# A change to a kernel

A Trainium2 kernel in Tile. Each change is traced through the code before it is run; then its result is given, and at the end why.

## The reference

~~~python
import jax, jax.numpy as jnp
from jax import lax
import numpy as np
D_MODEL = 2048
BATCH = 1
SEQ = 1024
DEPTH = 1
DEC_BATCH = 1
DEC_SEQ = 256
PAST_LEN = 128
HEAD_DIM = 128
N_HEADS_A = 8
N_KV_A = 2
N_HEADS_B = 8
D_A = N_HEADS_A * HEAD_DIM
D_KV_A = N_KV_A * HEAD_DIM
D_B = N_HEADS_B * HEAD_DIM
D_MIX = D_A + D_B
D_IN = D_A + 2 * D_KV_A + D_A + 4 * D_B
N_META = 16
GRID_W = 64
WIN_R_MAX = 8
WIN_C = 16
Q_BLOCK = 128
ROPE_THETA = 10000.0
EPS = 1e-6
kernel_name = "hymba_gqa_natten_encoder"
def rms_norm(x, w):
    xf = x.astype(jnp.float32)
    y = xf * lax.rsqrt(jnp.mean(xf * xf, axis=-1, keepdims=True) + EPS)
    return (y * w.astype(jnp.float32)).astype(x.dtype)
def split_points():
    sizes = [D_A, D_KV_A, D_KV_A, D_A, D_B, D_B, D_B, D_B]
    pts, acc = [], 0
    for s in sizes[:-1]:
        acc += s
        pts.append(acc)
    return pts
def axial_rope_tables(n_tok):
    t = jnp.arange(n_tok, dtype=jnp.int32)
    row = jnp.concatenate([jnp.full((N_META,), -1, jnp.int32), t // GRID_W]).astype(jnp.float32)
    col = jnp.concatenate([jnp.arange(N_META, dtype=jnp.int32), t % GRID_W]).astype(jnp.float32)
    half = HEAD_DIM // 2
    inv_freq = ROPE_THETA ** (-jnp.arange(0, half, 2, dtype=jnp.float32) / half)
    ang_r = row[:, None] * inv_freq[None, :]
    ang_c = col[:, None] * inv_freq[None, :]
    return (jnp.cos(ang_r), jnp.sin(ang_r), jnp.cos(ang_c), jnp.sin(ang_c))
def _rotate(x, cos, sin):
    x1, x2 = jnp.split(x, 2, axis=-1)
    c = cos[None, :, None, :]
    s = sin[None, :, None, :]
    return jnp.concatenate([x1 * c - x2 * s, x1 * s + x2 * c], axis=-1)
def apply_axial_rope(x, tabs):
    cr, sr, cc, sc = tabs
    xr, xc = jnp.split(x.astype(jnp.float32), 2, axis=-1)
    return jnp.concatenate([_rotate(xr, cr, sr), _rotate(xc, cc, sc)], axis=-1).astype(x.dtype)
def global_gqa(q, k, v):
    B, N = q.shape[0], q.shape[1]
    G = N_HEADS_A // N_KV_A
    scale = HEAD_DIM ** -0.5
    def attend(qb):
        L = qb.shape[1]
        qg = qb.reshape(B, L, N_KV_A, G, HEAD_DIM)
        s = jnp.einsum('blkgd,bskd->bkgls', qg, k).astype(jnp.float32) * scale
        p = jax.nn.softmax(s, axis=-1).astype(v.dtype)
        o = jnp.einsum('bkgls,bskd->blkgd', p, v)
        return o.reshape(B, L, D_A)
    o_meta = attend(q[:, :N_META])
    S = N - N_META
    nb = S // Q_BLOCK
    q_blocks = q[:, N_META:].reshape(B, nb, Q_BLOCK, N_HEADS_A, HEAD_DIM).transpose(1, 0, 2, 3, 4)
    o_real = lax.map(attend, q_blocks)
    o_real = o_real.transpose(1, 0, 2, 3).reshape(B, S, D_A)
    return jnp.concatenate([o_meta, o_real], axis=1)
def neighbourhood_tables(n_tok):
    rows = n_tok // GRID_W
    kr = min(WIN_R_MAX, rows)
    t = jnp.arange(n_tok, dtype=jnp.int32)
    r = t // GRID_W
    c = t % GRID_W
    r0 = jnp.clip(r - kr // 2, 0, rows - kr)
    c0 = jnp.clip(c - WIN_C // 2, 0, GRID_W - WIN_C)
    kr_idx = r0[:, None] + jnp.arange(kr, dtype=jnp.int32)[None, :]
    kc_idx = c0[:, None] + jnp.arange(WIN_C, dtype=jnp.int32)[None, :]
    key_idx = (kr_idx[:, :, None] * GRID_W + kc_idx[:, None, :]).reshape(n_tok, kr * WIN_C)
    off_r = kr_idx - r[:, None] + (WIN_R_MAX - 1)
    off_c = kc_idx - c[:, None] + (WIN_C - 1)
    bias_idx = (off_r[:, :, None] * (2 * WIN_C - 1) + off_c[:, None, :]).reshape(n_tok, kr * WIN_C)
    return key_idx, bias_idx
def neighbourhood_attention(q, k, v, rpb):
    B, N, H, Dh = q.shape
    S = N - N_META
    key_idx, bias_idx = neighbourhood_tables(S)
    W = key_idx.shape[1]
    rpb_flat = rpb.reshape(H, -1).astype(jnp.float32)
    scale = Dh ** -0.5
    qm, km, vm = q[:, :N_META], k[:, :N_META], v[:, :N_META]
    kx, vx = k[:, N_META:], v[:, N_META:]
    sm = jnp.einsum('bqhd,bkhd->bhqk', qm, km).astype(jnp.float32) * scale
    o_meta = jnp.einsum('bhqk,bkhd->bqhd', jax.nn.softmax(sm, axis=-1).astype(v.dtype), vm)
    def attend(args):
        qb, kidx, bidx = args
        kg = kx[:, kidx]
        vg = vx[:, kidx]
        s_win = jnp.einsum('bqhd,bqwhd->bhqw', qb, kg).astype(jnp.float32) * scale + rpb_flat[:, bidx][None]
        s_meta = jnp.einsum('bqhd,bkhd->bhqk', qb, km).astype(jnp.float32) * scale
        p = jax.nn.softmax(jnp.concatenate([s_meta, s_win], axis=-1), axis=-1).astype(v.dtype)
        return (jnp.einsum('bhqk,bkhd->bqhd', p[..., :N_META], vm)
                + jnp.einsum('bhqw,bqwhd->bqhd', p[..., N_META:], vg))
    nb = S // Q_BLOCK
    q_blocks = q[:, N_META:].reshape(B, nb, Q_BLOCK, H, Dh).transpose(1, 0, 2, 3, 4)
    o_real = lax.map(attend, (q_blocks, key_idx.reshape(nb, Q_BLOCK, W), bias_idx.reshape(nb, Q_BLOCK, W)))
    o_real = o_real.transpose(1, 0, 2, 3, 4).reshape(B, S, H * Dh)
    return jnp.concatenate([o_meta.reshape(B, N_META, H * Dh), o_real], axis=1)
def encoder_layer(h, norm_w, w_in, q_norm_a, k_norm_a, q_norm_b, k_norm_b, rpb, w_out, rope_tabs):
    B, N, _ = h.shape
    u = rms_norm(h, norm_w) @ w_in.astype(h.dtype)
    qa, ka, va, za, qb, kb, vb, zb = jnp.split(u, split_points(), axis=-1)
    qa = apply_axial_rope(rms_norm(qa.reshape(B, N, N_HEADS_A, HEAD_DIM), q_norm_a), rope_tabs)
    ka = apply_axial_rope(rms_norm(ka.reshape(B, N, N_KV_A, HEAD_DIM), k_norm_a), rope_tabs)
    va = va.reshape(B, N, N_KV_A, HEAD_DIM)
    ya = global_gqa(qa, ka, va) * jax.nn.silu(za)
    qb = rms_norm(qb.reshape(B, N, N_HEADS_B, HEAD_DIM), q_norm_b)
    kb = rms_norm(kb.reshape(B, N, N_HEADS_B, HEAD_DIM), k_norm_b)
    vb = vb.reshape(B, N, N_HEADS_B, HEAD_DIM)
    yb = neighbourhood_attention(qb, kb, vb, rpb) * jax.nn.silu(zb)
    y = jnp.concatenate([ya, yb], axis=-1) @ w_out.astype(h.dtype)
    return h + y
def setup_inputs(seed: int = 0) -> dict:
    key = jax.random.key(seed)
    ks = jax.random.split(key, 12)
    f32 = jnp.float32
    return {
        "x_prompt": jax.random.normal(ks[0], (BATCH, SEQ, D_MODEL), f32),
        "x_sample": jax.random.normal(ks[1], (DEC_BATCH, DEC_SEQ, D_MODEL), f32),
        "meta_tokens": jax.random.normal(ks[2], (N_META, D_MODEL), f32),
        "norm_w": 1.0 + 0.02 * jax.random.normal(ks[3], (DEPTH, D_MODEL), f32),
        "w_in": jax.random.normal(ks[4], (DEPTH, D_MODEL, D_IN), f32) * D_MODEL ** -0.5,
        "q_norm_a": 1.0 + 0.02 * jax.random.normal(ks[5], (DEPTH, HEAD_DIM), f32),
        "k_norm_a": 1.0 + 0.02 * jax.random.normal(ks[6], (DEPTH, HEAD_DIM), f32),
        "q_norm_b": 1.0 + 0.02 * jax.random.normal(ks[7], (DEPTH, HEAD_DIM), f32),
        "k_norm_b": 1.0 + 0.02 * jax.random.normal(ks[8], (DEPTH, HEAD_DIM), f32),
        "rpb": 0.1 * jax.random.normal(ks[9], (DEPTH, N_HEADS_B, 2 * WIN_R_MAX - 1, 2 * WIN_C - 1), f32),
        "w_out": jax.random.normal(ks[10], (DEPTH, D_MIX, D_MODEL), f32) * D_MIX ** -0.5,
    }
def reference(x_prompt, x_sample, meta_tokens, norm_w, w_in, q_norm_a, k_norm_a, q_norm_b, k_norm_b, rpb, w_out):
    def encode(x):
        B, S, _ = x.shape
        meta = jnp.broadcast_to(meta_tokens.astype(x.dtype)[None], (B, N_META, D_MODEL))
        h = jnp.concatenate([meta, x], axis=1)
        tabs = axial_rope_tables(S)
        for l in range(DEPTH):
            h = encoder_layer(h, norm_w[l], w_in[l], q_norm_a[l], k_norm_a[l],
                              q_norm_b[l], k_norm_b[l], rpb[l], w_out[l], tabs)
        return h[:, N_META:]
    y_prompt = encode(x_prompt)
    y_sample = encode(x_sample)
    return (y_prompt, y_sample)
_drawn_inputs = setup_inputs
def setup_inputs(seed=0):
    import zlib
    import numpy as np
    out = dict(_drawn_inputs(seed))
    spreads = {}
    factors = {'norm_w': 8.0,
     'q_norm_a': 8.0,
     'k_norm_a': 8.0,
     'q_norm_b': 8.0,
     'k_norm_b': 8.0,
     'rpb': 8.0}
    for name, (base, spread) in spreads.items():
        noise = np.random.default_rng([zlib.crc32(name.encode()), seed]).standard_normal(out[name].shape)
        drawn = base * np.exp(spread * noise) if base else spread * noise
        out[name] = __import__('jax').numpy.asarray(drawn.astype(out[name].dtype))
    for name, factor in factors.items():
        out[name] = (out[name] * factor).astype(out[name].dtype)
    return out
~~~

## The kernel

This version passes the check below. Parts that the changes do not touch are left out, as marked.

~~~python
from contextlib import ExitStack
import numpy as np
import concourse.bacc as bacc
import concourse.bass as bass
import concourse.bass_isa as bass_isa
import concourse.tile as tile
from concourse import mybir
from concourse.bass_utils import run_bass_kernel_spmd
from concourse.masks import make_identity
F32 = mybir.dt.float32
F32R = mybir.dt.float32r
AF = mybir.ActivationFunctionType
# ... lines 13 to 31 left out
NH = 8
# ... lines 33 to 40 left out
WCH = 4
LAG = 6
TH = (NP + NS) // 2
NT = TH // P
# ... lines 45 to 48 left out
class Kern:
    def __init__(self, tc, io):
        self.tc, self.nc, self.io = tc, tc.nc, io
    def split(self, hi, lo, full):
        nc = self.nc
        self.hi = nc.scalar.copy(hi, full).ins
        return nc.vector.tensor_tensor(out=lo, in0=full, in1=hi.bitcast(F32), op=ALU.subtract).ins
# ... lines 56 to 111 left out
    def square_x2(self, kt, rs):
        nc, n = self.nc, T2 // 2
        rb = self.scale2[0]
        for i, r in enumerate(rs):
            c = rb[:, n * i:n * i + n]
            with self.tc.issue_after(self.lasthi):
                nc.scalar.activation(c if kt == 0 else r, r, AF.Square, scale=DM ** -0.5)
            if kt:
                with self.tc.issue_after(self.lastsplit):
# ... lines 121 to 123 left out
    def load_all_x(self):
        nc = self.nc
        for kt in range(KT):
# ... lines 127 to 131 left out
            for h, l in ((ta[:, 0], ta[:, 1]), (tb[:, :NT2], tb[:, NX - NT2:])):
                r, n = l.bitcast(F32), l.shape[1]
                with self.tc.issue_after(self.early):
# ... lines 135 to 150 left out
    def strips(self, jobs, getx):
        nc, tc = self.nc, self.tc
        out = [[pool.tile([P, 512], F32, tag=tag, name="pp") for pool, tag in pools] for _, _, pools in jobs]
        for c in range(KT // WCH):
            ws = []
            for s, _, _ in jobs:
                with tc.high_priority(offset=self.woff):
                    w = self.raw.tile([P, WCH, P], F32, tag="raw", name="wr")
                    single = self.projected == 2 and c == 0 and not self.second
                    for i in range(0, WCH, 1 if single else WCH):
                        e = i + (1 if single else WCH)
                        self.lastw = nc.sync.dma_start(w[:, i:e], self.io["w_in"][s][:, c * WCH + i:c * WCH + e, :]).ins
                    wh = self.w.tile([P, WCH, P], F32R, tag="wh", name="wh")
                    wl = self.w.tile([P, WCH, P], F32R, tag="wl", name="wl")
                    if self.second and s not in AGAIN:
                        nc.sync.dma_start(wl[:].bitcast(F32), self.wld[s][:, c * WCH:(c + 1) * WCH, :])
                        nc.scalar.copy(wh[:], w[:])
                    else:
                        for i in range(0, WCH, 1 if single else WCH):
                            e = i + (1 if single else WCH)
                            self.lastsplit = self.split(wh[:, i:e], wl[:, i:e], w[:, i:e])
                            self.lasthi = self.hi
                ws.append((wh, wl))
                if not self.second and s not in AGAIN:
                    nc.sync.dma_start(self.wld[s][:, c * WCH:(c + 1) * WCH, :], wl[:].bitcast(F32))
            for b in range(len(jobs[0][1])):
                for k in range(WCH):
# ... lines 178 to 180 left out
                    for (wh, wl), ps, (_, blocks, _) in zip(ws, out, jobs):
                        p, n = ps[b], blocks[b][1]
                        nc.tensor.matmul(p[:, :n], wh[:, k, :], xh[:, :n], start=first, stop=False)
                        nc.tensor.matmul(p[:, :n], wh[:, k, :], xl[:, :n], start=False, stop=False)
                        nc.tensor.matmul(p[:, :n], wl[:, k, :], xh[:, :n], start=False, stop=last)
        return out
    def qk_evac(self, ps, o, n, wc, rope, segs, full=None):
# ... lines 188 to 336 left out
        ps = self.sp.tile([P, 2, QB], F32, tag="sp", name="sp")
        ps = ps[:].rearrange("p a b -> p (a b)")
# ... lines 339 to 412 left out
    def bias_table(self, h, name, shape):
        tab = self.tab.tile([P, *shape], F32, tag="bt", name=name)
        with self.tc.issue_after(self.lastw):
# ... lines 416 to 449 left out
    def project(self, *parts):
        if not self.second:
            self.projected += len(parts)
            if self.projected > 18:
                next(self.sums, None)
# ... lines 455 to 457 left out
            if 0 <= kt < KT:
                with self.tc.issue_after(self.lastw):
# ... lines 460 to 465 left out
    def w_sums(self):
# ... lines 467 to 469 left out
        for k in range(8):
            for o in range(0, FH, FB):
# ... lines 472 to 476 left out
                yield
                with self.tc.issue_after(self.lastsplit):
# ... lines 479 to 484 left out
                yield
# ... lines 486 to 590 left out
    def chunk2(self):
# ... lines 592 to 627 left out
            for i in range(2):
                t = self.v.tile([P, 8, P], F32, tag=f"v{i}", name="vw", align_bytes=ALIGN)
                for j in range(2):
                    o = 32 * WIN0[2 * i + j]
                    nc.sync.dma_start(t[:, 4 * j:4 * j + 4, :], self.vn[2 + h][:].rearrange("(t p) d -> p t d", t=4)[o:o + P])
                    v.append(t[:, 4 * j:4 * j + 4, :])
            return v, self.load_vm(2 + h)
        def q_strip(s, h, wc, rope):
            q = self.q.tile([P, 2, NP], F32R, tag="q", name="q", align_bytes=ALIGN)
            nc.sync.dma_start(q[:, :, :C1P].bitcast(F32), self.qd[h][:])
            def evac(ps):
                for p, (o, n) in zip(ps, BL):
                    rp = (ct[:, o:o + n], st[:, o:o + n]) if rope else None
                    self.qk_evac(p, o, n, wc, rp, [(0, n, q[:, 0, C1P + o:C1P + o + n], q[:, 1, C1P + o:C1P + o + n])])
                return q
            return s, BL, evac
        def z_strip(s, h):
            z = self.z.tile([P, NP], F32, tag="z", name="z")
            nc.sync.dma_start(z[:, :C1P], self.zd[h][:, :C1P])
            def evac(ps):
                for p, (o, n) in zip(ps, BL):
                    self.z_evac(p, o, n, [(0, n, z[:, C1P + o:C1P + o + n])])
                return z
            return s, BL, evac
        def qk_late(s, wc, dst):
            def evac(ps):
                for p, (o, n) in zip(ps, BL):
                    self.qk_evac(p, o, n, wc, None, [(0, n, dst[:, o:o + n], None)])
            return s, BL, evac
        def z_late(s, dst):
            def evac(ps):
                for p, (o, n) in zip(ps, BL):
                    zt = self.ev.tile([P, n], F32, tag="ev", name="zt")
                    self.z_evac(p, o, n, [(0, n, zt[:])])
                    nc.sync.dma_start(dst[:, C1P + o:C1P + o + n], zt[:])
            return s, BL, evac
        def k_load(g):
            k = self.k.tile([P, NP + NMETA], F32, tag="k1", name="kfull", align_bytes=ALIGN)
            nc.sync.dma_start(k[:, :C1P], self.kfd[g][:, :C1P])
            nc.sync.dma_start(k[:, C1P:NP], self.k2d[g][:])
            nc.sync.dma_start(k[:, NP:], self.kfd[g][:, C1P:])
            km = self.k.tile([P, 8, NMETA], F32R, tag="km", name="km")[:, :7]
            full = [k[:, NP:].unsqueeze(1).to_broadcast([P, n, NMETA]) for n in (4, 3)]
            nc.scalar.copy(km[:, :4], full[0])
            nc.vector.tensor_tensor(out=km[:, 4:], in0=full[1], in1=km[:, :3].bitcast(F32), op=ALU.subtract)
            return k, km.rearrange("p c m -> p (c m)")
        def q_load(h):
            qf = self.qf.tile([P, NP], F32, tag="qf", name="qfull")
            nc.sync.dma_start(qf[:, :C1P], self.qfd[h][:])
            nc.sync.dma_start(qf[:, C1P:], self.q2d[h][:])
            q = self.q.tile([P, 2, NP], F32R, tag="q", name="q", align_bytes=ALIGN)
            self.split(q[:, 0, :], q[:, 1, :], qf[:])
            return q, qf
        def z_load(h):
            z = self.z.tile([P, NP], F32, tag="z", name="z")
            nc.sync.dma_start(z[:], self.zd[h][:])
            return z
        def strips_of(t):
            return t.rearrange("p (g r) -> p g r", g=4)
        def run_block(h, b, q, z, k, v, tab):
            k, km = k
            v, vm = v
            if tab is not None:
                c = slice(64 * b, 64 * b + 64)
                q, qf = q
                self.attend_strip(q, qf, strips_of(z[:])[:, :, c], k, km, v[b], vm[:], tab, b,
                                  self.yd[1][:, b // 2:NP // P:2, h - 8, 64 * (b % 2):64 * (b % 2) + 64])
                return
            c = slice(QB * b, QB * b + QB)
            keys = [(k[:, 0, o:o + P], k[:, 1, o:o + P]) for o in range(0, NP, P)]
            self.attend(q[:, :, c], z[:, c], keys, km, v, vm[:], self.yd[0][:, 2 * b:2 * b + 2, h, :])
        def run(h, q, z, k, v, tab):
            for b in range(4):
                run_block(h, b, q, z, k, v, tab)
        def local_blocks():
            def load(h):
                k, v = k_load(2 + h), v_windows(h)
                tab, q, z = self.bias_table(h, "bt", (3, 384)), q_load(8 + h), z_load(8 + h)
                return q, z, k, v, tab
            tiles = load(0)
            for h in range(NH):
                for b in range(4):
                    run_block(8 + h, b, *tiles)
                    if b == 3 and h + 1 < NH:
                        tiles = load(h + 1)
                    yield
        pr = self.project
        kw, qw, kwb, qwb = (self.nqkw[:, i:i + 1] for i in (1, 0, 3, 2))
        late = []
        for h in range(NH):
            late += [v_rows_of(VB + h, 2 + h), qk_late(KB + h, kwb, self.k2d[2 + h]), qk_late(QB_ + h, qwb, self.q2d[8 + h]),
                     z_late(ZB + h, self.zd[8 + h])]
        def fill(n):
            for _ in range(min(n, len(late))):
                pr(late.pop(0))
        for g in range(2):
            if g == 0:
                k, _ = pr(k_strip(KA, 0, kw, True), v_rows_of(VA, 0))
            else:
                k, = pr(k_strip(KA + g, g, kw, True))
                pr(v_rows_of(VA + g, g))
            v = v_tiles(g)
            for h in range(4 * g, 4 * g + 4):
                z, = pr(z_strip(ZA + h, h) + (((self.sp, "sp"),) if h == 0 else ()))
                q, = pr(q_strip(QA + h, h, qw, True))
                run(h, q, z, k, v, None)
                fill(FILL)
        self.blocks = local_blocks()
# ... lines 736 to 742 stand in the diff
        cur = self.nc.cur_bb.bb.instructions
        last = {}
        for n, i in enumerate(cur):
            if n >= traced and i.engine in last:
                self.tc.add_manual_dep(i, last[i.engine], mybir.DependencyInfo(
                    mybir.DependencyClass.NoSync, mybir.DependencyReason.DATA), reason="in_order")
            last[i.engine] = i.name
        return len(cur)
    def y_load(self, p, t):
        def half(i, h):
            r = self.yr.tile([P, 8, P], F32, tag="yr", name="yr")
            self.nc.sync.dma_start(r[:], self.yd[i][:, NT * h + t])
            return r[:]
        if p in (1, 2):
            los = [self.w.tile([P, WCH, P], F32R, tag="wl", name="yl") for _ in range(2)]
            for i, l in enumerate(los):
                self.lasty = self.nc.sync.dma_start(l[:].bitcast(F32), self.yd[p - 1][:, t, WCH * i:WCH * i + WCH]).ins
            return los
        return [half(*x) for x in {7: [(0, 0), (0, 1)], 5: [(0, 1), (1, 1)], 6: [(0, 0)], 3: [(1, 0)], 4: [(1, 1)]}[p]]
    def y_operand(self, p, t, r):
        nc = self.nc
        if p in (1, 2):
            his, los, full = [], r, [l[:].bitcast(F32) for l in r]
            for l, f in zip(los, full):
                his.append(self.w.tile([P, WCH, P], F32R, tag="wh", name="yh"))
                self.split(his[-1][:], l[:], f)
            return his, los
        if p == 4:
            v = r[0]
        elif p == 7:
            v = r[0]
            nc.vector.tensor_tensor(out=v, in0=v, in1=r[1], op=ALU.subtract)
        else:
            v = self.ysum[t][:]
            a, b, op = {5: (r[0], r[-1], ALU.add), 6: (v, r[0], ALU.subtract), 3: (r[0], v, ALU.subtract)}[p]
            nc.vector.tensor_tensor(out=v, in0=a, in1=b, op=op)
        his, los = [], []
        for i in range(2):
            his.append(self.w.tile([P, WCH, P], F32R, tag="wh", name="yh"))
            los.append(self.w.tile([P, WCH, P], F32R, tag="wl", name="yl"))
            self.split(his[i][:], los[i][:], v[:, WCH * i:WCH * i + WCH])
        return his, los
    def w_load(self, p, j):
        b, k = divmod(j, 8)
        src = {1: (0, 0), 2: (8, 0), 3: (8, FH)}.get(p)
        r = self.xb.tile([P, FB], F32, tag="xb", name="ww", align_bytes=ALIGN)[:]
        if src is None:
            self.nc.sync.dma_start(r, self.td[p][:, k, FB * b:FB * b + FB])
        else:
            self.nc.sync.dma_start(r, self.io["w_out"][:, src[0] + k, src[1] + FB * b:][:, :FB])
        return r
    def w_operand(self, r):
        w = self.x.tile([P, 2, FB], F32R, tag="xa", name="wm", align_bytes=ALIGN)
        self.split(w[:, 0, :], w[:, 1, :], r)
        return w
    def x_load(self, p, t, b):
        if p not in (2, 7, 3, 4):
            return None
        o = self.ob.tile([P, FB], F32, tag="o", name="o")
        c, h = {2: (0, 0), 7: (1, 1), 3: (1, 0), 4: (0, 1)}[p]
        self.nc.sync.dma_start(o[:], self.io["xr"][:, NT * h + t, FH * c + FB * b:][:, :FB])
        return o
    def products(self, ws, y):
        nc = self.nc
        ps = self.pq.tile([P, FB], F32, tag="pq", name="pq")
        for k in range(8):
            wh, wl = ws[k][:, 0, :], ws[k][:, 1, :]
# ... lines 810 to 816 stand in the diff
        def add(out, a, b, op=ALU.add):
            nc.vector.tensor_tensor(out=out, in0=a, in1=b, op=op)
        if p == 1:
            self.U[i] = (self.us if i < 8 else self.raw).tile([P, FB], F32, tag="u" if i < 8 else "raw", name="u")
            nc.scalar.copy(self.U[i][:], ps)
            return None
        if p == 5:
            self.V[i] = self.vs.tile([P, FB], F32, tag="v", name="v")
            nc.scalar.copy(self.V[i][:], ps)
            return None
        u = self.U[i][:]
        if p == 6:
            add(u, ps, u)
            add(self.V[i][:], self.V[i][:], u)
            return None
        if p in (2, 4):
            add(o[:], o[:], u)
            add(o[:], o[:], ps, ALU.add if p == 2 else ALU.subtract)
            return o
        add(o[:], o[:], self.V[i][:])
        add(o[:], ps, o[:])
        if p == 7:
            add(u, ps, u)
        return o
    def store(self, o, p, t, b):
        c, h = {2: (0, 0), 7: (1, 1), 3: (1, 0), 4: (0, 1)}[p]
        self.nc.sync.dma_start(self.io["y"][:, NT * h + t, FH * c + FB * b:][:, :FB], o[:])
    def outproj(self, end_attention):
        self.U, self.V = {}, {}
        order = (1, 2, 5, 6, 7, 3, 4)
        N = 2 * NT * len(order)
        def step(n):
            q, r = divmod(n, 2 * NT)
            return order[q], *divmod(r, 2)
        def tile_of(m):
            return order[m // NT], m % NT
        M = NT * len(order)
        yr, ys, wr, ws, x, out = {}, {}, {}, {}, {}, {}
        def load_y(m):
            if m < M and m not in yr:
                yr[m] = self.y_load(*tile_of(m))
        def make_y(m):
            if m < M:
                load_y(m)
                ys[m] = self.y_operand(*tile_of(m), yr.pop(m))
        def load_w(q, j):
            if q < len(order):
                wr[q, j] = self.w_load(order[q], j)
        def make_w(q, j):
            if q < len(order):
                ws[q, j] = self.w_operand(wr.pop((q, j)))
        load_y(0)
        for j in range(16):
            if j == 12:
                load_y(1)
            load_w(0, j)
        make_y(0)
        for j in range(16):
            make_w(0, j)
        traced = None
        for n in range(N):
            p, t, b = step(n)
            q, m = n // (2 * NT), n // 2
            if n == 2 * NT - 1:
                for _ in self.blocks:
                    pass
            if n == 2 * NT:
                end_attention()
                traced = len(self.nc.cur_bb.bb.instructions)
            if n - 2 in out:
                self.store(out.pop(n - 2), *step(n - 2))
            last = t == NT - 1
            if NT - 3 <= t < NT - 1:
                with self.tc.issue_after(self.lasty):
                    for j in range(4):
                        load_w(q + 1, 8 * (t - NT + 3) + 4 * b + j)
            if q:
                for i in (n, n + 1, n + 2):
                    if i < N and i not in x:
                        x[i] = self.x_load(*step(i))
            direct = m + 1 < 2 * NT
            if direct:
                (load_y, make_y)[b](m + 1)
            elif m + 2 < M:
                load_y(m + 2)
            if b == 0 and not direct:
                make_y(m + 1)
            ps = self.products([ws[q, 8 * b + k] for k in range(8)], ys[m])
            if last:
                for k in range(8):
                    make_w(q + 1, 8 * b + k)
# ... lines 908 to 915 stand in the diff
            self.store(out[n], *step(n))
    def build(self):
        tc, nc, io = self.tc, self.nc, self.io
        self.woff = 300
        nc.scalar.preload_act_table_set("natural_log_exp_and_others")
        with tc.tile_pool(name="dr", bufs=1, space=DRAM) as dp, tc.tile_pool(name="const", bufs=1) as cp, \
                tc.tile_pool(name="raw", bufs=3) as self.raw, tc.tile_pool(name="w", bufs=4) as self.w:
            self.kd = [dp.tile([P, 2, NMETA + C1P], F32, name=f"kd{g}") for g in range(2)]
            self.kfd = [dp.tile([P, NMETA + C1P], F32, name=f"kfd{g}") for g in range(10)]
            self.vn = [dp.tile([NP, P], F32, name=f"vn{g}") for g in range(10)]
            self.vmd = [dp.tile([M3, P], F32, name=f"vmd{g}") for g in range(10)]
            self.qd = [dp.tile([P, 2, C1P], F32, name=f"qd{h}") for h in range(8)]
            self.qfd = [dp.tile([P, C1P], F32, name=f"qfd{h}") for h in range(16)]
            self.zd = [dp.tile([P, NP], F32, name=f"zd{h}") for h in range(16)]
            self.k2d = [dp.tile([P, T2], F32, name=f"k2d{g}") for g in range(10)]
            self.q2d = [dp.tile([P, T2], F32, name=f"q2d{h}") for h in range(16)]
            self.yd = [dp.tile([P, 2 * NT, 8, P], F32, name=f"yd{i}") for i in range(2)]
            self.x2d = [dp.tile([P, T2], F32, name=f"x2d{k}") for k in range(KT)]
            self.wld = [dp.tile([P, KT, P], F32, name=f"wld{c}") for c in range(52)]
            self.td = {p: dp.tile([P, 8, FH], F32, name=f"td{p}") for p in (5, 6, 7, 4)}
            self.ident = cp.tile([P, P], F32, name="ident")
            make_identity(nc, self.ident)
            self.nw = cp.tile([P, KT], F32, name="nw")
            self.nqkw = cp.tile([P, 4], F32, name="nqkw")
            self.qkw = cp.tile([P, 4], F32, name="qkw")
            with ExitStack() as ps, ExitStack() as es_y:
                def pool(stack, name, bufs, **kw):
                    setattr(self, name, stack.enter_context(tc.tile_pool(name=name, bufs=bufs, **kw)))
                for name, bufs in (("sp", 2), ("op", 1), ("tp", 1)):
                    pool(ps, name, bufs, space=PSUM)
                es_pp, es_one, es_x, es_attn, es_proj, es_late = (ExitStack() for _ in range(6))
                kw = {"reuse_waits": "tile"}
                pool(ps, "pad", 1, side="right")
                self.pad.tile([P, 24], F32, name="pad")
                pool(es_one, "one2", 1, side="right")
                pool(es_pp, "pp", 4, space=PSUM)
                pool(ps, "mt", 1)
                self.meta_tiles()
                work = (("s", 5), ("ph", 2), ("sm", 2), ("mx", 2), ("t", 6))
                raw = self.raw
                with ExitStack() as es_1:
                    pool(es_1, "x", 16, side="right")
                    for name, bufs in (("raw", 5), ("tab", 1), ("k", 1), ("v", 1), *work, ("y", 2), ("one", 1), ("ev", 9), ("xr", 10)):
                        pool(es_1, name, bufs)
                    self.chunk1()
                self.raw = raw
                pool(es_x, "x", 16, side="right", **kw)
                pool(es_x, "xb", 16, side="right", **kw)
                pool(es_proj, "ev", 8, side="right", **kw)
                for name, bufs in (("k", 1), ("v", 1), ("tab", 1), ("q", 1), ("z", 1), *work, ("y", 1), ("qf", 1)):
                    pool(es_attn, name, bufs, **kw)
                self.chunk2()
                es_proj.close()
                es_pp.close()
                pool(es_y, "pq", 4, space=PSUM, **kw)
                pool(es_late, "us", 8, side="right", **kw)
                def end_attention():
                    es_attn.close()
                    for name, bufs in (("yr", 4), ("ysp", 1), ("vs", 2 * NT), ("ob", 5)):
                        pool(es_y, name, bufs, **kw)
                    self.ysum = [self.ysp.tile([P, 8, P], F32, tag=f"ys{k}", name="ysum") for k in range(NT)]
                self.outproj(end_attention)
                es_late.close()
                es_x.close()
                es_one.close()
def _grid(rows):
    g, c, r, b = np.meshgrid(np.arange(rows // 4), np.arange(8), np.arange(4), np.arange(8), indexing="ij")
    r, c = (4 * g + r).reshape(-1), (8 * c + b).reshape(-1)
    return r * 64 + c, r, c
def _constants():
    half = 64
    inv = (np.float32(10000.0) ** (-np.arange(0, half, 2, dtype=np.float32) / np.float32(half))).astype(np.float32)
    (_, rs, cs), (_, rp, cp) = _grid(NS // 64), _grid(NP // 64)
    rows = np.concatenate([rs, rp[:C1P], np.full(NMETA, -1), rp[C1P:]]).astype(np.float32)
    cols = np.concatenate([cs, cp[:C1P], np.arange(NMETA), cp[C1P:]]).astype(np.float32)
    ar = inv[:, None] * rows[None, :]
    ac = inv[:, None] * cols[None, :]
    c = np.concatenate([np.cos(ar), np.cos(ar), np.cos(ac), np.cos(ac)]).astype(np.float32)
    s = np.concatenate([-np.sin(ar), np.sin(ar), -np.sin(ac), np.sin(ac)]).astype(np.float32)
    return {"ropec": c, "ropes": s}
def _bias(rpb):
# ... lines 997 to 1004 left out
    return np.where(ok, rpb[:, dr, dc], np.float32(NEG)).reshape(NH, P, 3, 384)
def _bias_sample(rpb):
# ... lines 1007 to 1013 left out
    return np.where(ok, rpb[:, dr, dc], np.float32(NEG)).reshape(NH, P, 2 * HALF)
# ... lines 1015 to 1021 left out
def kernel(x_prompt, x_sample, meta_tokens, norm_w, w_in, q_norm_a, k_norm_a, q_norm_b, k_norm_b, rpb, w_out):
# ... lines 1023 to 1028 left out
    ins = {
# ... lines 1030 to 1036 left out
    outs = {"y": (P, 2 * NT, DM)}
    nc = bacc.Bacc("TRN2", target_bir_lowering=False, num_devices=1, dynamic_dma_scratch_size=4096)
    io = {k: nc.dram_tensor(f"in_{k}", v.shape, mybir.dt.from_np(v.dtype), kind="ExternalInput").ap() for k, v in ins.items()}
# ... lines 1040 to 1042 left out
    r = run_bass_kernel_spmd(nc, [{f"in_{k}": v for k, v in ins.items()}], core_ids=[0])
# ... lines 1044 to 1047 left out
~~~

## The check

Each version is built for the chip and then run in the instruction-level simulator with its race detector on. The run must end, and the outputs must be finite and agree with the reference within bounds. A version can fail by a data race, a semaphore race, a deadlock, NaN or inf, wrong values, a read of memory that it has not written, or a refusal by the build. The simulator fills memory that was never written with NaN and refuses most reads of bytes that still belong to an earlier tile. Tile gives a tile its slot at its first write; tiles of one tag take their slots in the order in which the code first writes them, while other ready work may be reordered; a deadlock over slots is found when the kernel is built.

## Change 1, to the kernel above

~~~diff
--- before.py
+++ after.py
@@ -736,7 +736,7 @@
         n, done = len(late), 0
         for i in range(n):
             fill(1)
-            while done < 4 * (NH - 1) and done * n < 4 * (NH - 1) * (i + 1):
+            while done < 4 * (NH - 1) and done * n < 4 * (NH - 1) * (i + 1 + max(0, i + 5 - n) / 3):
                 next(self.blocks)
                 done += 1
     def in_order(self, traced):
@@ -810,7 +810,7 @@
             yh, yl = (a[k // WCH][:, k % WCH, :] for a in y)
             nc.tensor.matmul(ps[:], yh, wh, start=k == 0, stop=False)
             nc.tensor.matmul(ps[:], yh, wl, start=False, stop=False)
-            nc.tensor.matmul(ps[:], yl, wh, start=False, stop=k == 7)
+            self.lastmm = nc.tensor.matmul(ps[:], yl, wh, start=False, stop=k == 7).ins
         return ps[:]
     def out_sums(self, p, i, ps, o):
         nc = self.nc
@@ -908,8 +908,9 @@
             o = self.out_sums(p, 2 * t + b, ps, x.pop(n, None))
             if o:
                 out[n] = o
-            if 2 < n < 2 * NT:
-                next(self.blocks, None)
+            if n < 2 * NT:
+                with self.tc.issue_after(self.lastmm):
+                    next(self.blocks, None)
             if traced:
                 traced = self.in_order(traced)
         for n in sorted(out):
~~~

### Trace

1. The diff, hunk by hunk.
   - Hunk 1 alters the pace test of the `late` loop. The right side gains `max(0, i + 5 - n) / 3`. It decides how many `next(self.blocks)` calls follow each `fill(1)`. The tensors behind it include `k2d`, `q2d`, `zd` and `vn` (DRAM), and tags `k1`, `q`, `z`, `bt`.
   - Hunk 2 stores the last matmul of `products` in `self.lastmm`.
   - Hunk 3 replaces `if 2 < n < 2 * NT` by `n < 2 * NT`, and wraps the block in `issue_after(self.lastmm)`.

2. Values. `NT = TH // P`, with NP = 1024 and NS = 256, gives TH = 640, NT = 5 and 2*NT = 10. `late` starts with 8 * 4 = 32 entries. `fill(FILL)` runs once in each of 8 global heads, so n = 32 - 8*FILL. `FILL` is on a line left out.

3. What does each call of the generator need? Call number 4h+3 (from 0) runs block b = 3 of head h and then, before its `yield`, `tiles = load(h + 1)`. Thus `done` = 4h+4 implies that head h+1 is loaded. `load(7)` is in the call that takes `done` from 27 to 28. It calls `z_load(15)`: `dma_start(z[:], self.zd[h][:])`, all NP columns.

4. Who writes `zd[15]`? Chunk 2 writes `dst[:, C1P + o:C1P + o + n]` in `z_late(ZB + h, self.zd[8 + h])`. For h = 7 that is the very last entry of `late`, popped by `fill(1)` at i = n-1. The first chunk can only have supplied columns below C1P; `z_strip` likewise loads only `[:, :C1P]` and computes the rest.

5. Old pace. `done` reaches 28 once 27*n < 28*(i+1).
   - n = 24 (FILL 1): i+1 > 23.14, so i = 23, after the last fill.
   - n = 16: i+1 > 15.43, so i = 15.
   - n = 8: i+1 > 7.71, so i = 7.
   - n = 32 would give 27*32 = 864 < 868 at i = 30, before the last fill. That would already break the passing kernel, so FILL is not 0.

6. New pace, n = 24.
   - First trips are unchanged: i = 0 gives done*24 < 28, so `done` = 2.
   - Middle trip i = 11: 28*12 = 336, `done` = 14, as before.
   - i = 20: 28*21.33 = 597.3, `done` = 25.
   - i = 21: 28*22.67 = 634.7, `done` = 27.
   - i = 22: `max(0, 3) / 3` = 1, so the bound is 28*24 = 672. With `done` = 27, 648 < 672 holds, and the 28th call is made.
   - `load(7)` is therefore traced at i = 22, while `z_late(ZB + 7, self.zd[15])` is popped only at i = 23.

7. Does this depend on FILL? At i = n-2 the new term is exactly 1 and the bound is 28*n, so `done` becomes 28 one fill early for n = 24, 16 or 8. Only n = 0 would skip the loop, which would leave the edited expression without use.

8. Could Tile repair the order? Dependencies follow traced accesses. The load of `zd[15]` comes first in the code and the store second, so the store is ordered behind the load. That is not a race, but the load takes columns C1P to NP before anything has filled them. The first chunk writes `zd[15]` already, and nothing demands a refusal over a slot.

9. Are the other operands of `load(7)` affected? At i = 22 with n = 24, 31 entries have been popped, including `v_rows_of`, `qk_late` for `k2d[9]` and `qk_late` for `q2d[15]`. Only the gate z is missing. Its strip then multiplies the attention output of head 15 and flows through `yd[1]` into `y`.

10. Hunks 2 and 3. `self.lastmm` is set by `products` before use at the same n. Four blocks remain after the loop; they now run at n = 0 to 3 instead of 3 to 6. At n = 9 the `for _ in self.blocks` loop finds nothing, and `next(..., None)` is safe. These blocks are all of head 7, so no `load` runs inside. The added edge points from later TensorE instructions to an earlier matmul on the same engine, which adds no cycle. `yd[1]` is first read at p = 2, tiles of m >= 5; `load_y(5)` is traced at n = 8, after block 3. No fault there.

11. Weighing. The early read of `zd[15][:, C1P:]` follows from the traced order on every schedule for n = 8, 16 or 24. It is met before any NaN can reach `y`. The forecast is a read of memory never written. The remaining doubt is the unprinted `FILL`, and whether the fault is reported as the NaN that it carries.

Verdict before the run: it reads memory that it has not written, or goes out of bounds (chance of passing: 7 in 100).

### Result

The version produced NaN or inf.

~~~text
NonfiniteError: zd15_138 has 100352 nan elements, 76.5625%
~~~

## Trying a fix

Steps 6 to 8 found this fault. The message's zd15_138 is `zd[15]`: 100352 NaN over 128 partitions is 784 of 1024 columns, 76.5625%, likely those from C1P on. One repair is to hold call 28 until the last `fill(1)`; a cap does so for each possible n.

~~~diff
--- before.py
+++ after.py
@@ -737,5 +737,5 @@
         for i in range(n):
             fill(1)
-            while done < 4 * (NH - 1) and done * n < 4 * (NH - 1) * (i + 1 + max(0, i + 5 - n) / 3):
+            while done < 4 * (NH - 1) - (i + 1 < n) and done * n < 4 * (NH - 1) * (i + 1 + max(0, i + 5 - n) / 3):
                 next(self.blocks)
                 done += 1
~~~

The cap stops `done` at 27 until the last fill has stored `zd[15]`, so `load(7)` follows its writer. For n = 24, `load(6)` comes at i = 19, after `zd[14]` is popped; n = 16 and n = 8 leave more room. Four blocks still remain for n = 0 to 3 of the output projection. The new risk is an ordering fault in those earlier blocks, hidden until now by the NaN, but they contain no load and their edges form no cycle. Chance of passing: 88 in 100.

The patched version passed the check.

The run confirms that `load(7)` traced after the last `fill(1)` removes the fault; the patched version was not run on a chip. The patch cures it by putting the load behind its writer. It moves the 28th call from i = n-2 back to i = n-1, while the new bound still places the calls up to `done` = 27. The hunks on `lastmm` and on the blocks from n = 0 passed along with it, but no run tested them alone.

## Why change 1 failed

Tile takes its dependencies from the order in which accesses are traced, so a load traced before the store that fills its bytes is not ordered behind that store. The passing kernel had only the old bound as protection: it kept the call that traces `load(7)` back until the last entry of `late` had been popped. On a chip (not run) the load would take stale DRAM and spoil head 15, so the harm is real.

The trace in hindsight. The forecast was right about the cause: an unwritten read of `zd[15]`, which the check reported through its NaN fill. Steps 6 and 7 decided it and hold, and step 7 made the result independent of `FILL`.

The message settles one doubt: the fault shows as NaN. The value of `FILL` was left out and remains open. Step 10's clearing of the out-projection hunks fits the patched version, which keeps them and passed.

To carry over. When a pacing formula that interleaves a generator with a work list is changed, compute the trip on which each load inside the generator is traced. Compare it with the trip that pops the last writer of those bytes: the load must be traced after that writer.
